# A change to a kernel

A Trainium2 kernel in raw Bass. Each change is traced through the code before it is run; then its result is given, and at the end why.

## The inputs

From the reference program:

~~~python
D_MODEL = 1024
BATCH = 1
SEQ = 512
DEPTH = 2
HEAD_DIM = 64
ATTN_HEADS = 8
ATTN_KV_HEADS = 2
ATTN_GROUP = ATTN_HEADS // ATTN_KV_HEADS
WINDOW = 128
ATTN_BLOCK = 128
ROPE_THETA = 10000.0
RET_HEADS = 4
RET_DK = 64
RET_DV = 64
RET_CHUNK = 128
GLA_HEADS = 4
GLA_DK = 32
GLA_DV = 64
GLA_CHUNK = 64
GLA_GATE_RANK = 16
GLA_GATE_NORMALIZER = 16.0
EPS = 1e-6
ATTN_W = ATTN_HEADS * HEAD_DIM
RET_W = RET_HEADS * RET_DV
GLA_W = GLA_HEADS * GLA_DV
D_MIX = ATTN_W + RET_W + GLA_W
IN_SIZES = (
    ATTN_HEADS * HEAD_DIM, ATTN_KV_HEADS * HEAD_DIM, ATTN_KV_HEADS * HEAD_DIM, ATTN_W,
    RET_HEADS * RET_DK, RET_HEADS * RET_DK, RET_HEADS * RET_DV, RET_W,
    GLA_HEADS * GLA_DK, GLA_HEADS * GLA_DK, GLA_HEADS * GLA_DV, GLA_W,
    GLA_GATE_RANK,
)
D_IN = sum(IN_SIZES)
IN_SPLITS = [int(s) for s in np.cumsum(IN_SIZES)[:-1]]
Q_BLOCK = 128
LN_EPS = 1e-5
RMS_EPS = 1e-5
N_BUCKETS = 32
MAX_DISTANCE = 2048
N_BIAS_COLS = 16
A_HEADS = 4
A_QK = 64
A_V = 128
D_V = 64
def setup_inputs(seed=0):
    out = dict(first_inputs(seed))
    for name, value in second_inputs(seed + 1).items():
        if name != "x":
            out[name + "_2"] = value
    return out
def setup_inputs(seed=0):
    import zlib
    import numpy as np
    out = dict(_drawn_inputs(seed))
    spreads = {}
    factors = {'pre_norm_gain': 3.238,
     'post_norm_gain': 5.763,
     'attn_sinks': 8.0,
     'gla_gate_b': 8.0,
     'gla_norm_gain': 7.901,
     'ev_lambda_2': 3.077,
     'ev_subln_2': 8.0,
     'od_cmp_pe_2': 7.821,
     'od_q_norm_2': 8.0,
     'od_kv_norm_2': 8.0,
     'ffn_conv_b_2': 8.0}
    for name, (base, spread) in spreads.items():
        noise = np.random.default_rng([zlib.crc32(name.encode()), seed]).standard_normal(out[name].shape)
        drawn = base * np.exp(spread * noise) if base else spread * noise
        out[name] = jnp.asarray(drawn.astype(out[name].dtype))
    for name, factor in factors.items():
        out[name] = (out[name] * factor).astype(out[name].dtype)
    return out
~~~

## The kernel

This version passes the check below. Parts that the changes do not touch are left out, as marked.

~~~python
from contextlib import ExitStack
import numpy as np
import concourse.bass as bass
from concourse import mybir
F32 = mybir.dt.float32
F32R = mybir.dt.float32r
I32 = mybir.dt.int32
ACT = mybir.ActivationFunctionType
ALU = mybir.AluOpType
AX = mybir.AxisListType
P = 128
T = 512
B = 128
# ... lines 14 to 82 left out
class Side:
    def __init__(self):
        self.given, self.taken, self.last = {}, {}, None
        self.job = self.seg = self.turn = self.group = self.sq = self.step = 0
# ... lines 87 to 92 left out
    def after(self, sem, n=1):
# ... lines 94 to 102 left out
def build(nc, io, cst, out, stop=None):
    ctx = ExitStack()
    with ctx:
# ... lines 106 to 116 left out
        S = sb("S", [2, WIDEST])
# ... lines 118 to 150 left out
        PS = ctx.enter_context(nc.psum_tensor("PS", [P, 8, T], F32))
# ... lines 152 to 254 left out
        at_scores, at_scaled, at_exp, at_probs, at_turned, at_turn_free, at_values, at_mixed = (
            sem(f"at_{n}") for n in ("scores", "scaled", "exp", "probs", "turned", "turn_free", "values", "mixed"))
# ... lines 257 to 261 left out
        swa_scores, swa_scaled, swa_exp, swa_recip, swa_probs, swa_turned, swa_turn_free, swa_values, swa_mixed = (
            sem(f"swa_{n}") for n in ("scores", "scaled", "exp", "recip", "probs", "turned", "turn_free", "values", "mixed"))
        ret_scores, ret_masked, ret_values, ret_mixed = (sem(f"ret_{n}") for n in ("scores", "masked", "values", "mixed"))
        gla_far, gla_far_free, gla_own, gla_near, gla_weighed, gla_values, gla_mixed, gla_sums = (
            sem(f"gla_{n}") for n in ("far", "far_free", "own", "near", "weighed", "values", "mixed", "sums"))
# ... lines 267 to 297 left out
        def turned_halves(jobs, cos, sin):
            return [dict(j, how="halves", then=lambda of: dict(kind="N", chunks=[], of=of, cos=cos, sin=sin, by="dve", how="turn"))
# ... lines 300 to 420 left out
        def unit(groups, turns, values, dst, scale, joint=False, diff=False, gates=None, late=False):
# ... lines 422 to 433 left out
            return dict(groups=groups, turns=turns, values=values, dst=dst, scale=scale, joint=joint, diff=diff, gates=gates,
# ... lines 435 to 445 left out
            for t in range(4):
                for b in range(NB):
                    k0 = max(0, b - 1)
                    n = (b + 1 - k0) * B
                    got.append(dict(t=t, b=b, n=n, q=[half(AQ + t, h, b * B, B) for h in range(2)],
                                    k=[half(AK + (t // 2 + h) % 2, h, k0 * B, n) for h in range(2)], bias=WINDOW[:, 2 * B - n:2 * B],
                                    values=[ztok(AV, kb, 64 * (t // 2), 64) for kb in range(k0, b + 1)]))
            return got
        RET_STEPS = [(t, jb) for t in range(2) for jb in range(NB)]
        MIX_SLOTS = 18
        def block_range(n):
            return range(n // B)
        def even_units():
            got = []
            for h0 in (0, 2):
                for b in UNIT_BLOCKS:
                    n = (b + 1) * B
                    bias = back(BFULL4[:, h0:h0 + 2, :], b * B + 127, n)
                    groups = [group([[half(QA + 2 * m + h0 // 2, h, b * B, B)] for h in range(2)],
                                    [[half(KA + 2 * m + h0 // 2, h, 0, n)] for h in range(2)], n, bias) for m in range(2)]
                    turns = fours([(a, kb * B, B) for kb in range(b + 1) for a in range(2)])
                    values = [(a, ztok(VA + h0 + a, kb, 0, P)) for kb in range(b + 1) for a in range(2)]
                    got.append(unit(groups, turns, values, H[:, h0:h0 + 2, b * B:b * B + B], 64 ** -0.5, diff=True))
            for t in range(2):
                for b in UNIT_BLOCKS:
                    groups, turns, values, c = [], [], [], 0
                    for br, view in ((0, BWIN), (1, BD4), (2, BD16)):
                        k0 = max(0, b - 1) if br == 0 else 0
                        n = (b + 1 - k0) * B
                        groups.append(group([[half(BQ + 2 * br + t, h, b * B, B)] for h in range(2)],
                                            [[half(BK + 2 * br + t, h, k0 * B, n)] for h in range(2)],
                                            n, back(view[:, 2 * t:2 * t + 2, :], (b - k0) * B + 127, n), side=br == 0))
                        for kb in range(k0, b + 1):
                            for a in range(2):
                                turns.append((a, c + (kb - k0) * B, B))
                                values.append((a, ztok(BV + 2 * br + t, kb, 64 * a, 64)))
                        c += n
                    got.append(unit(groups, fours(turns), values, H[:, 4 + t, b * B:b * B + B], 64 ** -0.5, joint=True))
            return got
        def odd_units():
            got = []
            for t in range(4):
                g = t // 2
                for b in UNIT_BLOCKS:
                    n = (b + 1) * B
                    q = [[half(CQT + t, h, b * B, B)] for h in range(2)]
                    rows = [slice(64 * a, 64 * a + 64) for a in range(2)]
                    groups = [group(Z[:, CQT + t, b * B:b * B + B], KCB[:, 62 * g:62 * g + 62], 31,
                                    back(BFULL8[:, 2 * t:2 * t + 2, :], B * b + 480, 31, 16), side=True)]
                    bias = back(BFULL8[:, 2 * t:2 * t + 2, :], B * b + 511, n)
                    groups += [group(q, [[Z[r, kt + (g + a) % 2, 0:n]] for a, r in enumerate(rows)], n, bias) for kt in (SK, WK)]
                    values = [(a, VC[:, g, :]) for a in range(2)]
                    turns = []
                    for br, vt in ((0, SV), (1, WV)):
                        for kb in range(b + 1):
                            for a in range(2):
                                turns.append((a, 31 + br * n + kb * B, B))
                                values.append((a, ztok(vt, kb, 64 * g, 64)))
                    gates = [GATES[:, b * 24 + br * 8 + 2 * t:b * 24 + br * 8 + 2 * t + 2] for br in range(3)]
                    got.append(unit(groups, [[(a, 0, 31) for a in range(2)]] + fours(turns), values,
                                    H[:, t, b * B:b * B + B], 64 ** -0.5, gates=gates, late=b == 0))
            for t in range(4):
                for b in UNIT_BLOCKS:
                    n = (b + 1) * B
                    r0 = [32 * ((2 * t + a) % 4) for a in range(2)]
                    q = [[half(QN + t, a, b * B, B), Z[r0[a]:r0[a] + 32, QR + t // 2, b * B:b * B + B]] for a in range(2)]
                    k = [[half(KN + t, a, 0, n), Z[r0[a]:r0[a] + 32, KR, 0:n]] for a in range(2)]
                    bias = back(CAUSAL, b * B + 127, n).unsqueeze(1).broadcast_to([P, 2, n])
                    turns = fours([(a, kb * B, B) for kb in range(b + 1) for a in range(2)])
                    values = [(a, ztok(MV + t, kb, 64 * a, 64)) for kb in range(b + 1) for a in range(2)]
                    got.append(unit([group(q, k, n, bias)], turns, values, H[:, 4 + t, b * B:b * B + B], 96 ** -0.5))
            return got
        LOWS_AT = {True: {17: (0, 1, 2, 3, 4)},
                   False: {22: (0,), 23: (1,), 24: (2,), 25: (3,), 28: (4,), 32: (5,), 33: (6,)}}
        HIGHS_AT = {True: {18: (0, 1), 19: (2, 3, 4)},
                    False: {21: (0,), 22: (1,), 23: (2,), 24: (3,), 26: (4,), 30: (5,), 34: (6,)}}
        UNITS = {"even_mix": even_units(), "odd_mix": odd_units()}
        OWNER, TURN_BANK = [], []
        def turns_collected(at):
# ... lines 525 to 531 stand in the diff
                u["before"] = filled.get(u["se"])
                filled[u["se"]] = u
                for g in u["groups"]:
                    seen = sides if g["side"] else mains
                    g["free"] = (seen[-1] if seen else 0) if g["side"] else (seen[-2] if len(seen) > 1 else 0)
                    g["bank"] = 4 if g["side"] else 2 * (len(mains) % 2)
                    n_score, n_scaled = n_score + 2, n_scaled + 2
                    g["ready"], g["count"] = n_score, n_scaled
                    seen.append(n_scaled)
                n_exp += len(u["softmaxes"])
                n_prob += len(u["softmaxes"]) if not u["diff"] else 4
                n_value += 2
                u["exps"], u["probs"], u["done"] = n_exp, n_prob, n_value
                u["maxima"] = [n_scaled - 1 + a for a in range(2)] if u["joint"] else \
                    [g["count"] - 1 + a for g in u["groups"] for a in range(2)]
                u["turn"], u["ring"] = len(TURN_BANK), len(OWNER)
# ... lines 548 to 553 stand in the diff
            places = {4 * pair + i for i in range(4)}
            return max(n for n, u in enumerate(units) if any((u["place"] + i) % 10 in places for i in range(len(u["turns"]))))
        stages = [("mod", 0)]
        for l in range(LAYERS):
            stages += [(s, l) for s in ("prenorm", "proj", "mix", "out")][0 if l else 1:]
        stages += [("even_in", 0), ("even_mix", 0), ("even_out", 0), ("up", 0), ("down", 0),
                   ("odd_in", 0), ("odd_up", 0), ("odd_mix", 0), ("odd_out", 0), ("up", 1), ("down", 1)]
        if stop:
            stages = stages[:stages.index(stop) + 1]
        else:
            stages += [("store", 0)]
        def jobs_of(s, l):
            plans = {"mix": lambda: mod_steps(l), "proj": lambda: first_jobs(l),
                     "out": lambda: out_jobs(io["w_out"][l], 8, "copy"), "even_in": even_jobs,
                     "even_out": lambda: out_jobs(io["ev_w_out_2"][0], 6, "res"),
                     "odd_in": odd_jobs, "odd_up": mla_jobs,
                     "odd_out": lambda: out_jobs(io["od_w_out_2"][0], 8, "res"),
                     "up": lambda: up_jobs(l), "down": lambda: down_jobs(l)}
            return plans[s]() if s in plans else []
        N_HI = sum(len(inputs_of(s)) for s, _ in stages if s != "store")
        LINEAR = ("proj", "out", "even_in", "even_out", "up", "down", "odd_in", "odd_up", "odd_out")
        BANKS = {"mod": len(VECTORS) + KD + len(HOT_CUTS), "mix": 4}
        IDLE = {"mod": 5, "prenorm": 4, "out": 6, "even_out": 7, "down": 7, "odd_out": 7, "odd_in": 3}
        HEADS_OF = {("up", 0): 0, ("odd_in", 0): 1, ("up", 1): 2, ("store", 0): 3}
        TAILS = ("out", "even_out", "down", "odd_out")
        HOLDS = ("proj", "even_in", "odd_up")
        N_CENTRED, LAG = 4, 3
        THREE = [("even_in", 0), ("up", 0), ("odd_in", 0), ("up", 1)]
        BEFORE_THREE = [stages[n - 1] for n in range(1, len(stages)) if stages[n] in THREE]
        def squares_before(s, l):
            n = {"mod": KD, "mix": 4, "even_mix": 4, "odd_in": 5}
            return sum(KD if t in TAILS or (t, m) == ("prenorm", 1) else n.get(t, 0)
                       for t, m in stages[:stages.index((s, l))])
        def used_before(s, l):
            return sum(KD - 2 for t, _ in stages[:stages.index((s, l))] if t in TAILS + ("mod",))
        def reused(base, k):
            return base + max(1, k - 2)
        GROUPS = [[(4, 1, 0), (2, 0, 16)], [(2, 1, 16)]]
        GROUP_STEPS = [[(3, 3, 2, 3, 2, 3), (3, 2, 3)], [(2, 2, 2, 2, 0, 0), (0, 0, 0)]]
        def group_count(l, g):
            return sum(len(x) for x in GROUPS[:l]) + g + 1
        def steps_through(l, g):
            return KD + 3 + sum(len(mod_steps(x)) for x in range(l)) + sum(sum(x) for x in GROUP_STEPS[l][:g + 1])
        def split_chunks():
            c, landed, n_jobs, n_used, got = 0, [0] * SLOTS, 0, 0, []
            turn, freed = 0, [None, None, None]
            for s, l in stages:
                n_jobs += BANKS.get(s, 0)
                first = len(got)
                for j in jobs_of(s, l):
                    for i, parts in enumerate(j["chunks"]):
                        landed[c % SLOTS] += 16 * len(parts)
                        if j["kind"] == "F":
                            last = i == len(j["chunks"]) - 1
                            n_used += not last
                            done = (acc_ready, n_jobs + 1) if last else (w_used, n_used)
                            third = (s, l) in THREE and len(got) == first + 1
                            pair, turn = (2, turn) if third else (turn, 1 - turn)
                            got.append((RING[:, c % SLOTS, 0:parts[0][2], :], (loaded[c % SLOTS], landed[c % SLOTS]), c,
                                        pair, freed[pair]))
                            freed[pair] = done
                        c += 1
                    n_jobs += j["kind"] not in ("M", "N")
            return got
        N_CONST = [0]
        BIAS_IN = {"even_mix": 16 * 4, "odd_in": 16 * 6, "odd_up": 16 * 6, "odd_mix": 16 * 7}
        C_IN = 16 * 3
        ROWS_IN = 16 * sum(len(g) for g in VECTORS[1:])
        block = ctx.enter_context(nc.Block())
        @block.gpsimd
        def _(pool):
            n_const = [0]
            def load(dst, src):
                n_const[0] += 1
                pool.dma_start(dst, src).then_inc(const_in, 16)
            pool.dma_start(HOT, cst["onehot"]).then_inc(hot_in, 16)
            pool.dma_start(TABLE[0:32, :], io["rel_bias_2"]).then_inc(hot_in, 16)
            pool.wait_ge(pe_met, 1)
            pool.wait_ge(dve_met, 1)
# ... lines 633 to 690 left out
        def _(pe):
# ... lines 692 to 742 left out
            def last_sums(mean, squares):
# ... lines 744 to 746 left out
                pe.wait_ge(sq_ready, squares + KD)
                mm(MSQ_PS, ONES_D, SQS[:, (KD - 1) % 2, :], start=False, stop=True).then_inc(me.signals(msq_ready), 1)
            def square_sum(k, ring, squares):
                pe.wait_ge(sq_ready, squares + k + 1)
# ... lines 751 to 780 left out
                    elif j["kind"] == "F":
                        k, total = 0, sum(parts[0][2] for parts in j["chunks"])
                        for parts in j["chunks"]:
                            nk, i2 = parts[0][2], pairs[at_split[0]]
                            landed[at_chunk[0] % SLOTS] += 16 * len(parts)
                            at_chunk[0] += 1
                            at_split[0] += 1
                            pe.wait_ge(w_split, at_split[0])
                            for i in range(nk):
                                if meet and j is jobs[0] and k == NF - 4:
                                    pe.wait_ge(act_met, meet)
                                    pe.wait_ge(dve_met, meet)
                                if n_taken < n_inputs and (k >= n_taken or j["src"] is not src):
                                    n = 1 if j["src"] is src else n_inputs - n_taken
                                    pe.wait_ge(lo_ready, me.after(lo_ready, n))
                                    n_taken += n
                                ins = products(bank, i2, i, k, k == total - 1, j["src"])
                                k += 1
                            if k < total:
                                ins.then_inc(me.signals(w_used), 1)
                    elif j["kind"] == "G":
                        w, nk = slot(j["chunks"][0])
                        if s == "odd_in":
                            pe.wait_ge(x_shifted, 2 * KD)
                        n = len(j["reads"])
                        for k0 in range(0, n, 4):
                            for q in range(4):
                                ins = mm(bank[32 * q:32 * q + m, :], w[:, (k0 + q) % nk, 0:m], j["reads"][k0 + q],
                                         start=(k0 == 0), stop=(k0 == n - 4))
                    elif j["kind"] == "C":
                        if j["kv"] == 0 and j["h"] == 0:
                            pe.wait_ge(cmp_ready, me.after(cmp_ready))
                        for a, parts in enumerate(j["chunks"]):
                            w, nk = slot(parts)
                            for i in range(nk):
                                k = 8 * a + i
                                ins = mm(bank[:, 0:62], w[:, i, :], CMPIN[:, j["kv"], k, :], start=(k == 0), stop=(k == 15))
                    elif j["kv"] == 0:
                        w, nk = slot(j["chunks"][0])
                        for i in range(2):
                            ins = mm(bank[:, 0:62], w[:, i, :], H1[:, i, :], start=(i == 0), stop=(i == 1))
                    else:
                        w, nk = slot(j["chunks"][0])
                        for g in range(2):
                            for i in range(2):
                                ins = mm(bank[0:31, g * 64:g * 64 + 64], H1[:, i, 31 * g:31 * g + 31], w[:, i, 0:64],
                                         start=(i == 0), stop=(i == 1))
                    done(ins)
            def head_sums(ones, n, squares, of):
                for i in range(n):
                    bank = begin("act")
                    pe.wait_ge(sq_ready, squares + i + 1)
                    done(mm(bank, ones, of[:, i, :], start=True, stop=True))
            def attention(units):
                def scores(u, g):
                    if g["free"]:
                        pe.wait_ge(at_scaled, g["free"])
                    if u["gates"] and g["side"]:
                        mm(PS[:, g["bank"], 0:2 * g["n"]], g["q"], g["k"], start=True, stop=True).then_inc(at_scores, 2)
                        return
                    last = len(g["q"][0]) - 1
                    for k in range(last + 1):
                        for a in range(2):
                            out = PS[:, g["bank"], a * g["n"]:(a + 1) * g["n"]] if g["side"] else PS[:, g["bank"] + a, 0:g["n"]]
                            if g["side"] and a:
                                pe.wait_ge(at_scores, g["ready"] - 1)
                            ins = mm(out, g["q"][a][k], g["k"][a][k], start=(k == 0), stop=(k == last))
                            if k == last:
                                ins.then_inc(at_scores, 1)
                def turn(u, i):
                    if i == 0:
                        pe.wait_ge(at_probs, u["probs"])
                    at = u["turn"] + i
                    if turns_collected(at):
                        pe.wait_ge(at_turn_free, turns_collected(at))
                    buf = SE[u["se"]]
                    for x, (a, c, w) in enumerate(u["turns"][i]):
                        c += a * u["width"]
                        ins = nc.tensor.transpose(PS[0:w, TURN_BANK[at], x * B:x * B + B], buf[:, c:c + w], IDN)
# ... lines 860 to 867 stand in the diff
                    for a in range(2) if u["diff"] else [None]:
# ... lines 869 to 875 stand in the diff
                def head_sums():
                    pe.wait_ge(at_scaled, units[-1]["groups"][-1]["count"])
                    for k in range(4):
                        pe.wait_ge(sq_ready, n_sq + k + 1)
                        ins = mm(PS[32 * k:32 * k + 32, 0, :], ONES_128[:, 0:32], SQ4[:, k, :], start=True, stop=True)
                    ins.then_inc(sub_sums, 1)
                def head_rstd():
                    pe.wait_ge(sub_rstd, 1)
                    for k in range(4):
                        r = slice(32 * k, 32 * k + 32)
                        ins = mm(PS[:, k, :], ONES_128[r, :], RSUB[r, :], start=True, stop=True)
                    ins.then_inc(sub_spread, 1)
                even = units is UNITS["even_mix"]
                n = len(units)
                for i in range(-1, n + 4):
                    turns = range(len(units[i - 3]["turns"])) if 0 <= i - 3 < n else []
                    groups = units[i + 1]["groups"] if i + 1 < n else []
                    for x in range(max(len(turns), len(groups))):
                        if x < len(turns):
                            turn(units[i - 3], x)
                        if x < len(groups):
                            scores(units[i + 1], groups[x])
                    if 0 <= i - 4 < n:
                        values(units[i - 4])
                    if even and i == 16:
                        head_sums()
                    if even and i == 17:
                        head_rstd()
            def swa_lane(l):
                todo, n0 = swa_pairs(), 16 * l
                def scores(i):
                    u = todo[i]
                    for a in range(2):
                        if n0 + i:
                            pe.wait_ge(swa_scaled, 2 * (n0 + i) - 1 + a)
                        mm(PS[:, a, 0:u["n"]], u["q"][a], u["k"][a], start=True, stop=True).then_inc(swa_scores, 1)
                def turn(i):
                    nb = todo[i]["n"] // B
                    pe.wait_ge(swa_probs, 2 * (n0 + i + 1))
                    if n0 + i:
                        pe.wait_ge(swa_turn_free, n0 + i)
                    for a in range(2):
                        for c in range(nb):
                            ins = nc.tensor.transpose(PS[:, 4, (a * nb + c) * B:(a * nb + c + 1) * B],
                                                      pair_e(i % 3, a, 2 * B)[:, c * B:c * B + B], IDN)
                    ins.then_inc(swa_turned, 1)
                def values(i):
                    u = todo[i]
                    nb = u["n"] // B
                    pe.wait_ge(swa_turn_free, n0 + i + 1)
                    if n0 + i:
                        pe.wait_ge(swa_mixed, n0 + i)
                    for c in range(nb):
                        for a in range(2):
                            ins = mm(PS[64 * a:64 * a + 64, 5, 0:B], u["values"][c], PAIR_ET[:, i % 3, a, c, :],
                                     start=(c == 0), stop=(c == nb - 1))
                            if c == nb - 1:
                                ins.then_inc(swa_values, 1)
                scores(0)
                yield
                for i in range(MIX_SLOTS):
                    if i + 1 < len(todo):
                        scores(i + 1)
                    if i >= 2:
                        values(i - 2)
                    yield
                    if 0 <= i - 1 < len(todo):
                        turn(i - 1)
                    yield
            def state_lane(l):
                def gate_logits():
                    bank = begin("dve")
                    for tt in range(NB):
                        ins = mm(bank[:, tt * B:tt * B + B], Z[:, GAT, tt * B:tt * B + B], GWB[l], start=True, stop=True)
                    done(ins)
                def running_sums():
                    pe.wait_ge(gla_to_pe, me.after(gla_to_pe))
                    bank = begin("act")
# ... lines 954 to 1110 left out
            def gla_head_sums(squares, l):
                pe.wait_ge(mod_added, group_count(l, len(GROUPS[l]) - 1))
                for i in range(2):
                    pe.wait_ge(sq_ready, squares + i + 1)
# ... lines 1115 to 1125 left out
            for n_met, (s, l) in enumerate(stages, 1):
# ... lines 1127 to 1188 left out
                elif s in ("even_mix", "odd_mix"):
                    attention(UNITS[s])
# ... lines 1191 to 1217 left out
        def _(act):
# ... lines 1219 to 1315 left out
                            act.wait_ge(halves_used, n_halves[0] - 3)
                        to = HALVES[n_halves[0] % 4]
                        n_halves[0] += 1
                        for q in range(4):
                            other = 32 * (q ^ 1)
                            fn(to[32 * q:32 * q + 32, :], bank[other:other + 32, :], ACT.Copy).then_inc(me.signals(act_step), 1)
                        fn(j["dst"], bank, ACT.Copy).then_inc(me.signals(acc_free_act), 1)
                    elif how == "gates":
                        act.wait_ge(gates_open, j["l"] + 1)
                        for q in range(4):
                            r = slice(32 * q, 32 * q + m)
                            fn(j["dst"][r, :], bank[r, :], ACT.Copy).then_inc(me.signals(act_step if q < 3 else acc_free_act), 1)
                    elif how == "silu":
                        fn(j["dst"], bank, ACT.Silu).then_inc(me.signals(acc_free_act), 1)
                    elif how == "shift":
                        for a, to in enumerate((j["dst"], j["second"])):
                            r = slice(64 * a, 64 * a + 64)
                            fn(to[0:64, :], bank[r, :], ACT.Copy).then_inc(me.signals(act_step), 1)
                            fn(to[64:128, 0:T - 1], bank[r, 1:T], ACT.Copy) \
                                .then_inc(me.signals(acc_free_act if a else act_step), 1)
                    elif how == "rstd":
                        a = 0 if j["first"] == 0 else 1
                        fn(NORM_RS[:, a, :], bank, ACT.Ln, bias=EPS5).then_inc(me.signals(acc_free_act), 1)
                        if a:
                            act.wait_ge(*me.last)
                            fn(NORM_RS, NORM_RS, ACT.Exp, scale=-0.5).then_inc(me.signals(rstd_ready), 1)
                    elif how == "swap":
                        for a in range(2):
                            fn(j["second"][64 - 64 * a:128 - 64 * a, :], bank[64 * a:64 * a + 64, :], ACT.Copy) \
                                .then_inc(me.signals(act_step), 1)
                        fn(j["dst"], bank, ACT.Copy).then_inc(me.signals(acc_free_act), 1)
                    elif how == "sigmoid":
                        fn(j["to"], bank[:, 0:96], ACT.Sigmoid).then_inc(me.signals(acc_free_act), 1)
                    elif how == "turned":
                        fn(j["to"], bank[:, 0:j["to"].shape[1]], ACT.Copy).then_inc(me.signals(acc_free_act), 1)
                    elif how == "gelu":
                        act.wait_ge(*me.last)
                        fn(H1[:, j["h"], :], bank[:, 0:62], ACT.Gelu_apprx_tanh).then_inc(me.signals(acc_free_act), 1)
                    elif how == "kct":
                        fn(KCB, X[:, 0, 0:124], ACT.Copy, scale=0.0).then_inc(me.signals(act_step), 1)
                        act.wait_ge(*me.last)
                        for n in range(4):
                            g, a = n // 2, n % 2
                            r, c = slice(64 * a, 64 * a + 64), 62 * g + 31 * a
                            fn(KCB[r, c:c + 31], bank[r, 31 * g:31 * g + 31], ACT.Copy) \
                                .then_inc(me.signals(act_step if n < 3 else acc_free_act), 1)
                    elif how == "vc":
                        fn(VC, bank[0:31, 0:128].rearrange("p (g d) -> p g d", g=2), ACT.Copy) \
                            .then_inc(me.signals(acc_free_act), 1)
                    elif how == "conv":
                        fn(GPAD[:, n % 2, 2:T + 2], bank, ACT.Copy).then_inc(me.signals(acc_free_act), 1)
                        n += 1
                weights(min(at_split[0] + (3 if to_three else 2), upto))
                if tail is not None and jobs[0]["how"] == "res":
                    act.wait_ge(mean_ready, me.after(mean_ready))
                    fn(MEAN2, MEAN_PS, ACT.Square).then_inc(me.signals(mean_sq), 1)
                    me.after(msq_ready)
                    act.wait_ge(var_ready, me.after(var_ready))
                    rstd(RS, RS, EPS5)
                elif tail is not None:
                    act.wait_ge(msq_ready, me.after(msq_ready))
                    rstd(RS, MSQ_PS, EPS6)
            def attention(units):
                def exp(u, i):
                    act.wait_ge(at_scaled, u["maxima"][i])
                    a, c, w, at = u["softmaxes"][i]
                    c += a * u["width"]
                    x = SE[u["se"]][:, c:c + w]
                    fn(x, x, ACT.Exp, bias=UNIT_MAX[u["n"] % 3][:, at:at + 1], scale=-1.0,
                        accum_out=UNIT_DEN[u["n"] % 3][:, at:at + 1]).then_inc(at_exp, 1)
                def collect(u, i):
                    four, at, ring = u["turns"][i], u["turn"] + i, u["ring"] + i
                    w = four[0][2]
                    act.wait_ge(at_turned, at + 1)
                    if ring >= 10:
                        act.wait_ge(at_values, OWNER[ring - 10]["done"])
                    fn(ET_SLOTS[(u["place"] + i) % 10][0:w, 0:len(four), :],
                        PS[0:w, TURN_BANK[at], 0:len(four) * B].rearrange("p (x q) -> p x q", x=len(four)), ACT.Copy) \
# ... lines 1394 to 1400 stand in the diff
                    for k in range(4):
                        fn(SQ4[:, k, :], H[:, k, :], ACT.Square).then_inc(me.signals(sq_ready), 1)
                def head_rstd():
                    act.wait_ge(sub_sums, 1)
                    fn(RSUB, PS[:, 0, :], ACT.Ln, bias=EPS5).then_inc(me.signals(act_step), 1)
                    act.wait_ge(*me.last)
                    fn(RSUB, RSUB, ACT.Exp, scale=-0.5).then_inc(me.signals(sub_rstd), 1)
                def high(k):
                    act.wait_ge(*me.last)
# ... lines 1410 to 1419 stand in the diff
                        if x < len(exps):
# ... lines 1421 to 1426 stand in the diff
                        high(k)
                    for c in range(2):
                        if i - 5 >= max(place_left(units, chunks[at_split[0] + a][3]) for a in range(c + 1)):
                            weights(at_split[0] + c + 1)
            def swa_lane(l):
                todo, n0 = swa_pairs(), 16 * l
                def exps(i):
                    n = todo[i]["n"] + 1
                    for a in range(2):
                        at = 2 * (i % 3) + a
                        act.wait_ge(swa_scaled, 2 * (n0 + i) + a + 1)
                        fn(pair_e(i % 3, a, n), PAIR_S[:, i % 3, a, 0:n], ACT.Exp, bias=NMAX[:, at:at + 1], scale=-1.0,
                            accum_out=DEN[:, at:at + 1]).then_inc(me.signals(swa_exp), 1)
                def collect(i):
                    nb = todo[i]["n"] // B
                    act.wait_ge(swa_turned, n0 + i + 1)
                    fn(PAIR_ET[:, i % 3, :, 0:nb, :], PS[:, 4, 0:2 * nb * B].rearrange("p (a b q) -> p a b q", a=2, b=nb), ACT.Copy) \
                        .then_inc(me.signals(swa_turn_free), 1)
                def mixed(i):
                    t, b = todo[i]["t"], todo[i]["b"]
                    act.wait_ge(swa_values, 2 * (n0 + i + 1))
                    fn(H[:, t, b * B:b * B + B], PS[:, 5, 0:B], ACT.Copy).then_inc(me.signals(swa_mixed), 1)
                def normalise(i):
                    n, r = todo[i]["n"], i % 3
                    act.wait_ge(swa_recip, n0 + i + 1)
                    for a in range(2):
                        e = pair_e(r, a, n)
                        fn(e, e, ACT.Copy, scale=RDEN[:, 2 * r + a:2 * r + a + 1]).then_inc(me.signals(swa_probs), 1)
                for i in range(MIX_SLOTS):
                    if i < len(todo):
                        exps(i)
                    if 0 <= i - 1 < len(todo):
                        normalise(i - 1)
                    yield
                    if i >= 2:
                        mixed(i - 2)
                    if 0 <= i - 1 < len(todo):
                        collect(i - 1)
                    yield
            def state_lane(l):
                def log_decays():
                    me.emptied_by("dve")
                    act.wait_ge(gla_to_act, me.after(gla_to_act))
                    fn(z(TMP), z(TMP), ACT.Exp, scale=-1.0).then_inc(me.signals(act_step), 1)
                    act.wait_ge(*me.last)
                    fn(z(TMP), z(TMP), ACT.Ln, bias=ONE).then_inc(me.signals(gla_act), 1)
                def running_sums():
                    bank = take()
                    fn(z(BT), bank, ACT.Copy).then_inc(me.signals(acc_free_act), 1)
                def decays():
                    act.wait_ge(gla_to_act, me.after(gla_to_act))
                    fn(z(Q1)[:, B:T], z(Q1)[:, B:T], ACT.Exp).then_inc(me.signals(act_step), 1)
                    fn(z(Q2), z(Q2), ACT.Exp).then_inc(me.signals(act_step), 1)
                    fn(GK1, GK1, ACT.Exp).then_inc(me.signals(gla_act), 1)
                def ret_mix(t):
                    act.wait_ge(ret_values, 2 * (8 * l + 4 * t + 4))
                    fn(H[:, 4 + t, :], PS[:, 6, :], ACT.Copy).then_inc(me.signals(ret_mixed), 1)
                def within(qb):
                    for keys in GK2[qb % 2]:
                        act.wait_ge(keys_to_exp, me.after(keys_to_exp))
                        fn(keys, keys, ACT.Exp).then_inc(me.signals(keys_exp), 1)
                    act.wait_ge(gla_to_act, me.after(gla_to_act))
                    fn(GPROD[qb % 2], GPROD[qb % 2], ACT.Exp).then_inc(me.signals(gla_act), 1)
                def far(qb):
                    for jb in range(qb):
                        act.wait_ge(gla_far, 6 * l + (0, 0, 1, 3)[qb] + jb + 1)
                        fn(GS[jb], PS[:, 2 + ((0, 2, 5, 9)[qb] + jb) % 2, :], ACT.Copy).then_inc(me.signals(gla_far_free), 1)
                def near_kept(qb):
                    act.wait_ge(gla_summed, NB * l + qb + 1)
                    fn(GPROD[qb % 2][:, 0:2, :], PS[:, 2 + ((0, 2, 5, 9)[qb] + qb + 1) % 2, 0:2 * P].rearrange("p (t j) -> p t j", t=2),
                       ACT.Copy).then_inc(gla_kept, 1)
                def mod_copied(g):
                    act.wait_ge(mod_used, steps_through(l, g))
                    rows = 32 * GROUPS[l][g][0]
                    fn(RS[0:rows, :], PS[0:rows, 7, :], ACT.Copy).then_inc(me.signals(mod_rows), 1)
                def gla_mix(qb):
                    act.wait_ge(gla_values, 2 * (NB * l + qb + 1))
                    fn(H[:, 6:8, qb * B:qb * B + B], PS[:, 6, 0:2 * B].rearrange("p (a i) -> p a i", a=2), ACT.Copy) \
                        .then_inc(me.signals(gla_mixed), 1)
# ... lines 1506 to 1580 left out
            for n_met, (s, l) in enumerate(stages, 1):
# ... lines 1582 to 1643 left out
                elif s in ("even_mix", "odd_mix"):
                    if s == "odd_mix":
                        act.preload_act_table_set(LN_EXP)
                    attention(UNITS[s])
# ... lines 1648 to 1683 left out
        def _(dve):
# ... lines 1685 to 1731 left out
            def squared(n, squares):
                dve.wait_ge(sq_ready, squares + n)
# ... lines 1734 to 1770 left out
            def linear(jobs, l, tail=None, hold=False, three=False, to_three=False):
                n, upto = 0, at_split[0] + sum(len(j["chunks"]) for j in jobs if j["kind"] == "F") if hold else len(chunks)
                weights(at_split[0] + 1)
                for i, j in enumerate(jobs):
# ... lines 1775 to 1785 left out
                    if j["kind"] == "N":
                        {"turn": turned_by_halves, "windows": windows, "norms": norms}[j["how"]](j)
# ... lines 1788 to 1823 left out
            def attention(units):
                def scaled(u):
# ... lines 1826 to 1828 left out
                    if u["n"] >= 3:
                        dve.wait_ge(at_exp, every[u["n"] - 3]["exps"])
# ... lines 1831 to 1841 left out
                def normalise(u):
                    buf, den, rden = SE[u["se"]], UNIT_DEN[u["n"] % 3], UNIT_RDEN[u["n"] % 2]
                    dve.wait_ge(at_exp, u["exps"])
# ... lines 1845 to 1856 left out
                    if u["diff"]:
# ... lines 1858 to 1874 left out
                n, every, even = len(units), UNITS["even_mix"] + UNITS["odd_mix"], units is UNITS["even_mix"]
                for i in range(n + 2):
                    if i < n:
                        scaled(units[i])
                    if i >= 2:
                        normalise(units[i - 2])
                    if even and i == 17:
                        head_scaled()
                    if i == n + 1 and not even:
                        weights(at_split[0] + 1)
                    for k in LOWS_AT[even].get(i, ()):
                        low(k, H[:, k, :], None, HI_MIXED)
                        if even and k == 1:
# ... lines 1888 to 2095 left out
            def angles(which):
# ... lines 2097 to 2100 left out
                for n in which:
                    r, c, turns = z(23 + 3 * n), z(24 + 3 * n), z(25 + 3 * n)
# ... lines 2103 to 2105 left out
                    ts(turns, r, float(1 / (2 * np.pi)), whole, ALU.mult, ALU.add).then_inc(me.signals(dve_step), 1)
                    dve.wait_ge(*me.last)
                    ts(turns, turns, whole, None, ALU.subtract).then_inc(me.signals(dve_step), 1)
                    for part in parts:
                        dve.wait_ge(*me.last)
                        stt(r, turns, -part, r, ALU.mult, ALU.add).then_inc(me.signals(dve_step), 1)
# ... lines 2112 to 2118 left out
            for n_met, (s, l) in enumerate(stages, 1):
# ... lines 2120 to 2183 left out
                elif s in ("even_mix", "odd_mix"):
                    dve.wait_ge(bias_in, BIAS_IN[s])
                    attention(UNITS[s])
# ... lines 2187 to 2289 left out
~~~

## The check

Each version is built for the chip and then run in the instruction-level simulator with its race detector on. The run must end, and the outputs must be finite and agree with the reference within bounds. A version can fail by a data race, a semaphore race, a deadlock, NaN or inf, wrong values, a read of memory that it has not written, or a refusal by the build. The simulator fills memory that was never written with NaN and refuses most reads of bytes that still belong to an earlier tile.

## Change 1, to the kernel above

~~~diff
--- before.py
+++ after.py
@@ -525,7 +525,7 @@
             return max((n + 1 for n in range(at) if TURN_BANK[n] == TURN_BANK[at]), default=0)
         def count_units():
             n_unit = n_score = n_scaled = n_exp = n_prob = n_value = 0
-            mains, sides, filled = [], [], {}
+            mains, sides, filled, read = [], [], {}, {4: 0, 7: 0}
             for u in UNITS["even_mix"] + UNITS["odd_mix"]:
                 u["n"], n_unit = n_unit, n_unit + 1
                 u["se"] = u["n"] % 4 if u["n"] < len(UNITS["even_mix"]) else 4 + u["n"] % 8
@@ -548,6 +548,9 @@
                 u["place"] = u["ring"] + (4 if u["n"] < len(UNITS["even_mix"]) else 0)
                 OWNER.extend([u] * len(u["turns"]))
                 TURN_BANK.extend(5 + (u["turn"] + i) % 2 for i in range(len(u["turns"])))
+                latent = u["n"] >= len(UNITS["even_mix"]) + 16
+                u["values_bank"] = 4 if latent and u["n"] % 2 else 7
+                u["mixed_before"], read[u["values_bank"]] = read[u["values_bank"]], u["n"] + 1
                 u["turned"] = len(TURN_BANK)
         count_units()
         def place_left(units, pair):
@@ -860,8 +863,8 @@
                     ins.then_inc(at_turned, 1)
                 def values(u):
                     pe.wait_ge(at_turn_free, u["turned"])
-                    if u["n"]:
-                        pe.wait_ge(at_mixed, u["n"])
+                    if u["mixed_before"]:
+                        pe.wait_ge(at_mixed, u["mixed_before"])
                     blocks = [(ET_SLOTS[(u["place"] + i) % 10][0:w, x, :]) for i, four in enumerate(u["turns"])
                               for x, (a, c, w) in enumerate(four)]
                     last = len(blocks) - 2
@@ -869,7 +872,7 @@
                         for i, ((b, v), probs) in enumerate(zip(u["values"], blocks)):
                             if a is not None and b != a:
                                 continue
-                            out = PS[:, 7, b * B:b * B + B] if u["diff"] else PS[64 * b:64 * b + 64, 7, 0:B]
+                            out = PS[:, 7, b * B:b * B + B] if u["diff"] else PS[64 * b:64 * b + 64, u["values_bank"], 0:B]
                             ins = mm(out, v, probs, start=(i < 2), stop=(i >= last))
                             if i >= last:
                                 ins.then_inc(at_values, 1)
@@ -1394,7 +1397,7 @@
                         .then_inc(at_turn_free, 1)
                 def mixed(u):
                     act.wait_ge(at_values, u["done"])
-                    out = PS[:, 7, 0:2 * B].rearrange("p (a q) -> p a q", a=2) if u["diff"] else PS[:, 7, 0:B]
+                    out = PS[:, 7, 0:2 * B].rearrange("p (a q) -> p a q", a=2) if u["diff"] else PS[:, u["values_bank"], 0:B]
                     fn(u["dst"], out, ACT.Copy).then_inc(me.signals(at_mixed), 1)
                 def squares():
                     act.wait_ge(*me.last)
@@ -1410,10 +1413,6 @@
                     inputs([H[:, k, :]], even and k < 4, k, HI_MIXED)
                 n, even = len(units), units is UNITS["even_mix"]
                 for i in range(n + 5):
-                    if 0 <= i - 5 < n:
-                        mixed(units[i - 5])
-                    if even and i == 13:
-                        squares()
                     exps = range(len(units[i - 1]["softmaxes"])) if 0 <= i - 1 < n else []
                     turns = range(len(units[i - 3]["turns"])) if 0 <= i - 3 < n else []
                     for x in range(max(len(exps), len(turns))):
@@ -1421,6 +1420,12 @@
                             exp(units[i - 1], x)
                         if x < len(turns):
                             collect(units[i - 3], x)
+                        if x == 0 and 0 <= i - 5 < n:
+                            mixed(units[i - 5])
+                    if not exps and not turns and i >= 5:
+                        mixed(units[i - 5])
+                    if even and i == 13:
+                        squares()
                     if even and i == 16:
                         head_rstd()
                     for k in HIGHS_AT[even].get(i, ()):
~~~

### Trace

1. The diff, hunk by hunk.
- Hunk 1: adds `read = {4: 0, 7: 0}` in `count_units`.
- Hunk 2: adds `latent`, `u["values_bank"]` (PSUM bank 4 or 7) and `u["mixed_before"]`.
- Hunk 3: PE `values` waits on `at_mixed` for `u["mixed_before"]` instead of `u["n"]`.
- Hunk 4: non-diff value matmuls write bank `u["values_bank"]`.
- Hunk 5: ACT `mixed` reads that bank.
- Hunks 6 and 7: `mixed(units[i - 5])` and `squares()` move from the top of the ACT trip to later in it. Touched: `at_values`, `at_mixed`, `me.last`, `H`, `SQ4`.

2. Unit counts. `UNIT_BLOCKS` is left out. `latent` uses 16 for four values of `t`, which gives 4 blocks, matching T/B = 4. Even units: 8 diff (n 0..7) and 8 joint (n 8..15). Odd units: 16 gated (n 16..31) and 16 latent (n 32..47). The passing `squares()` at i == 13 follows `mixed(units[7])` at i = 12, the last diff unit, which agrees with these counts.

3. `mixed_before` by hand. Unit 0: bank 7, value 0, `read[7]` = 1. Unit 1: 1. Through unit 32 the value equals n, the old wait. Unit 33: bank 4, value 0, `read[4]` = 34. Unit 34: bank 7, value 33. Unit 35: bank 4, value 34. Unit 46: 45. Unit 47: 46. `mixed` adds 1 per unit in unit order, so `at_mixed` ≥ m+1 means unit m was copied out. Unit 35's 34 covers unit 33, the last reader of bank 4. Each bank's overwrite follows its own last copy.

4. Who else uses bank 4? `g["bank"] = 4 if g["side"]`. The side groups are the `br == 0` groups of joint units and the first group of gated units. Latent units build `group(q, k, n, bias)` with no `side` argument, like the main groups of gated units. `TURN_BANK` uses 5 and 6, main scores 0..3. The last side group belongs to unit 31. Unit 33 is the first values write to bank 4, and it has no `at_mixed` wait.

5. Is that write ordered after DVE's read of unit 31's side scores? `values` begins with `pe.wait_ge(at_turn_free, u["turned"])`. That is ACT's last collect for unit 33, which waits `at_turned` from PE's `turn`. `turn` waits `at_probs` ≥ `u["probs"]` from DVE's `normalise(unit 33)`, which waits `at_exp` for unit 33. A more direct line exists on PE itself. `scores` of unit 32 has `g["free"] = seen[-2]`, the count of unit 31's second group, and unit 33 waits for the count of unit 31's third group. Both counts exceed the side group's count on `at_scaled`. PE passes these waits at odd trips 15 and 16, and `values(units[17])` comes at trip 21. The body of `scaled` is left out; the counts show 2 increments per group in group order. The wait `pe.wait_ge(at_scaled, g["free"])` orders the pair.

6. Accumulation flags in bank 4. With `a` = None, values alternate heads, `start=(i < 2)` starts head 0 on partitions 0..63 and head 1 on 64..127. The Trainium skill's page "PSUM — Partial Sum Buffer" states that a first matmul clears the written-bits only on the quadrants it writes, and that groups in different quadrants of one bank are independent. Both groups start with `start=True`, so stale side scores are overwritten. `mixed` reads `PS[:, 4, 0:B]`, all 128 partitions written by those two groups, after `at_values` ≥ `u["done"]`. PE writing and ACT reading PSUM are legal; no space grows.

7. New overlap: `values(34)` on bank 7 may run while `mixed(33)` reads bank 4. The banks differ. `at_values` is incremented only by matmuls, which the Trainium skill's page "TensorE: Matmul & The Clock Gate" says finish in program order, so `done` still names one event. Bank 4 after the stage: unit 47 writes it and `mixed(47)` reads it at the last ACT trip. Before the change the same late read was on bank 7. The stage meeting and the banks of `odd_out` are left out.

8. Does every unit still get one `mixed`? With n units, i runs 0..n+4. `exps` is non-empty for i in 1..n and `turns` for i in 3..n+2, so the inner loop has an x == 0 for i in 1..n+2 and calls `mixed` for i in 5..n+2. For i = n+3 and n+4 both are empty and the second branch calls `mixed(units[n-2])` and `mixed(units[n-1])`. At i = 0, `i >= 5` blocks it. The two branches exclude each other; the total is n, in order.

9. Deadlock? ACT trip i now runs `exp(i-1, 0)`, `collect(i-3, 0)`, then `mixed(i-5)`. PE trip i runs turns of i-3 and scores of i+1, then `values(i-4)`, which waits for `mixed(i-5)` at most.
- `collect(i-3, 0)` needs PE's `turn(i-3, 0)`, first in PE trip i. That needs PE trip i-1 finished: `values(i-5)` needs `mixed(i-6)` and the collects of i-5, from ACT trips i-1 and i-2. It also needs `normalise(i-3)` at DVE trip i-1, which waits on exps from ACT trip i-2.
- Its ring wait is on `at_values` of `OWNER[ring - 10]`. For x = 0 that owner is an earlier unit. A gated unit at b = 3 has 16/4 + 1 = 5 turns, so ten back from the first turn of i-3 lies in unit i-5 or earlier. That `values` ran in PE trip i-1, before any need of `mixed(i-5)`.
- `exp(i-1, 0)` needs `scaled(i-1)` at DVE trip i-1 and scores from PE trip i-2.
No printed wait points forward to `mixed(i-5)`.

10. DVE `low(k, H[:, k, :], ...)` sits in DVE's stream and could block on ACT. Odd `LOWS_AT` starts at DVE trip 22 with k = 0, after `scaled(22)`; `H[:, 0]` is complete with `mixed(3)` at ACT trip 8. Tightest case: k = 6 at DVE trip 33, complete with `mixed(27)` at ACT trip 32, with `high(6)` at ACT trip 34, which needs nothing beyond `scaled(31)` of DVE trip 31. The printed lines give k = 4: `mixed(19)` at trip 24, `high(4)` at 26, `low` at 28. ACT trip 26 needs `scaled(25)`, earlier than DVE trip 28. The bodies of `low` and `inputs` are left out.

11. `me.last`. `exp` and `collect` increment without `me.signals`, so they leave `me.last` alone. At i = 13 `mixed(units[8])` still precedes `squares()`, whose `act.wait_ge(*me.last)` is `at_mixed` ≥ 9, covering units 0..7 that fill `H[:, 0:4]`. `high(k)` still follows `mixed` and `squares` within the trip, so its wait names the same signal. PE's `head_sums` at trip 16 waits on `sq_ready`; ACT trip 13 depends only on PE trips up to 13, so no cycle forms.

12. Neighbours on ACT. `mixed` now sits between `collect(.., 0)` and `exp(.., 1)`. It reads bank 7 or 4 and writes `H`; they touch banks 5/6, `ET_SLOTS`, `SE` and `UNIT_DEN`. The bytes are disjoint.

13. Weighing. No step reached a fault. The riskiest new access is unit 33's write to bank 4 with `mixed_before` = 0, closed by `pe.wait_ge(at_scaled, g["free"])` in the scores of units 32 and 33. The residual risk is the reuse of bank 4 in the next stage, whose lines are left out. The version is expected to pass.

Verdict before the run: it passes the check (chance of passing: 85 in 100).

### Result

The version passed the check. It also gave the right result on a Trainium2 chip.

## Why change 1 passed

A near version failed with a data race:

~~~text
PsumBankConflict: PSUM bank conflict (core 0): PE WRITE(PS) and the earlier Activation READ(PS) both use PSUM bank 7, partitions 0-31, and nothing orders them: the earlier instruction is Activation instruction #710 and engine PE is only synchronized with Activation instructions through #702.
Prior Instruction I-12306 : ACT Activation wait:S[at_values]>=2 out=[dt.float32@H_50_set+128:[[4096, 128], [512, 2], [1, 128]]] in=[dt.float32@PS_set+3584:[[4096, 128], [1, 256]], 0, 1, 0] func=ActivationFunctionType.Copy  update:S[at_mixed]++1
[cut]
~~~

From that version to this one (the hunks that bear on the fault; 2 others are left out):

~~~diff
--- before.py
+++ after.py
@@ -548,8 +548,8 @@
                 u["place"] = u["ring"] + (4 if u["n"] < len(UNITS["even_mix"]) else 0)
                 OWNER.extend([u] * len(u["turns"]))
-                odd = u["n"] >= len(UNITS["even_mix"])
-                TURN_BANK.extend(5 + (u["turn"] + i) % (3 if odd else 2) for i in range(len(u["turns"])))
-                u["out"] = PS[:, 4, B + B * (u["n"] % 2):2 * B + B * (u["n"] % 2)] if odd else \
-                    PS[:, 7, 2 * B * (u["n"] % 2):2 * B * (u["n"] % 2) + 2 * B]
+                TURN_BANK.extend(5 + (u["turn"] + i) % 2 for i in range(len(u["turns"])))
+                latent = u["n"] >= len(UNITS["even_mix"]) + 16
+                u["values_bank"] = 4 if latent and u["n"] % 2 else 7
+                u["mixed_before"], read[u["values_bank"]] = read[u["values_bank"]], u["n"] + 1
                 u["turned"] = len(TURN_BANK)
         count_units()
@@ -864,6 +864,6 @@
                 def values(u):
                     pe.wait_ge(at_turn_free, u["turned"])
-                    if u["n"] > 1:
-                        pe.wait_ge(at_mixed, u["n"] - 1)
+                    if u["mixed_before"]:
+                        pe.wait_ge(at_mixed, u["mixed_before"])
                     blocks = [(ET_SLOTS[(u["place"] + i) % 10][0:w, x, :]) for i, four in enumerate(u["turns"])
                               for x, (a, c, w) in enumerate(four)]
@@ -873,5 +873,5 @@
                             if a is not None and b != a:
                                 continue
-                            out = u["out"][:, b * B:b * B + B] if u["diff"] else u["out"][64 * b:64 * b + 64, 0:B]
+                            out = PS[:, 7, b * B:b * B + B] if u["diff"] else PS[64 * b:64 * b + 64, u["values_bank"], 0:B]
                             ins = mm(out, v, probs, start=(i < 2), stop=(i >= last))
                             if i >= last:
@@ -1398,5 +1398,5 @@
                 def mixed(u):
                     act.wait_ge(at_values, u["done"])
-                    out = u["out"].rearrange("p (a q) -> p a q", a=2) if u["diff"] else u["out"][:, 0:B]
+                    out = PS[:, 7, 0:2 * B].rearrange("p (a q) -> p a q", a=2) if u["diff"] else PS[:, u["values_bank"], 0:B]
                     fn(u["dst"], out, ACT.Copy).then_inc(me.signals(at_mixed), 1)
                 def squares():
~~~

The rule comes from the Trainium skill's page "PSUM — Partial Sum Buffer": two engines on one bank and quadrant at once collide, even on disjoint columns. The message agrees.

The near version alternated halves of bank 7 (unit 0 columns 0..255, unit 1 columns 256..511) and waited `pe.wait_ge(at_mixed, u["n"] - 1)` only `if u["n"] > 1`. The message's ACT copy waits `at_values>=2` and reads 256 columns at `PS_set+3584` (7 × 512): that is `mixed` of unit 0. The PE write is cut from the message. In the printed lines only `values` writes bank 7 in the even stage, and units 2 and later wait for `at_mixed` ≥ 1, which leaves `values` of unit 1. That call's only wait, `at_turn_free`, covers collects of ACT trip 4, while `mixed(units[0])` comes in trip 5.

Here `u["mixed_before"], read[u["values_bank"]] = read[u["values_bank"]], u["n"] + 1` tracks the last reader per bank, and `pe.wait_ge(at_mixed, u["mixed_before"])` waits for it. Unit 1 waits for 1. The wait loosens only where whole banks alternate: unit 34 (bank 7) waits for 33, unit 35 (bank 4) for 34.

Unit 33 writes bank 4 with no `at_mixed` wait. The bank's earlier user, unit 31's side scores, is covered by `pe.wait_ge(at_scaled, g["free"])` in the scores of units 32 and 33 (odd trips 15 and 16), ahead of that write at trip 21.

The trace in hindsight. Step 10 is false in one point: `high(6)` at ACT trip 34 needs more than `scaled(31)`. It follows `collect(units[31], x)`, which needs PE's `turn` and so `normalise(units[31])` at DVE trip 33. No cycle forms, because that `normalise` comes before `low(6, ...)` in the same trip. Step 3 decided it: the per-bank values of `mixed_before` (33, 34, 45, 46 for units 34, 35, 46, 47) recount correctly. Step 5 closed the first write to bank 4, and step 8 the count of `mixed` calls.

Several steps rested on left-out lines: step 2 inferred four blocks for `UNIT_BLOCKS`, step 4 the default of `side` in `group`, steps 5 and 9 the bodies of `scaled` and `normalise`, step 10 those of `low` and `inputs`. The passing run shows that no fault arose at these points in this build, nor from step 7's doubt about bank 4 in the next stage.

To carry over. When a change loosens the wait between a PE write and an ACT copy out of PSUM by alternating buffers, check that the buffers are different banks (or quadrants), not column halves of one bank. Check also that each write, the first to a borrowed bank included, waits for that bank's last reader.
